# A change to a kernel

A Trainium2 kernel in raw Bass. Each change is traced through the code before it is run; then its result is given, and at the end why.

## The inputs

From the reference program:

~~~python
D_MODEL = 1024
BATCH = 1
SEQ = 256
DEPTH = 2
CHUNK = 64
Q_BLOCK = 128
EPS = 1e-6
POOL_WIDTH = D_MODEL // 4
POOL_WINDOWS = (2, 4, 8, 16)
POOL_GROUPS = len(POOL_WINDOWS)
POOL_GROUP_DIM = POOL_WIDTH // POOL_GROUPS
FOX_HEAD_DIM = 64
FOX_WIDTH = D_MODEL - POOL_WIDTH
FOX_HEADS = FOX_WIDTH // FOX_HEAD_DIM
SB_WIDTH = D_MODEL // 2
SB_HEAD_DIM = 64
SB_HEADS = SB_WIDTH // SB_HEAD_DIM
MLSTM_WIDTH = D_MODEL - SB_WIDTH
MLSTM_HEADS = 4
MLSTM_HEAD_DIM = MLSTM_WIDTH // MLSTM_HEADS
CONV_WIDTH = 4
D_FF = 7 * D_MODEL // 2
N_EXPERTS = 8
TOP_K = 2
EXPERT_ROWS = 128
EVEN_IN = POOL_WIDTH + 3 * FOX_WIDTH + FOX_HEADS
ODD_IN = 3 * SB_WIDTH + 4 * MLSTM_WIDTH + 2 * MLSTM_HEADS
kernel_name = 'hybrid_pool_fox_stickbreak_mlstm_moe_trunk'
F32 = jnp.float32
_drawn_inputs = setup_inputs
def setup_inputs(seed: int = 0) -> dict:
    key = jax.random.key(seed)
    ks = jax.random.split(key, 24)
    n_even = (DEPTH + 1) // 2
    n_odd = DEPTH // 2
    def dense(k, shape, fan_in):
        return jax.random.normal(k, shape, F32) * fan_in ** -0.5
    def gain(k, shape):
        return 1.0 + 0.1 * jax.random.normal(k, shape, F32)
    return {
        'x': jax.random.normal(ks[0], (BATCH, SEQ, D_MODEL), F32),
        'norm_mix_g': gain(ks[1], (DEPTH, D_MODEL)),
        'norm_ffn_g': gain(ks[2], (DEPTH, D_MODEL)),
        'norm_final_g': gain(ks[3], (D_MODEL,)),
        'ev_w_in': dense(ks[4], (n_even, D_MODEL, EVEN_IN), D_MODEL),
        'ev_b_forget': jax.random.uniform(ks[5], (n_even, FOX_HEADS), F32, 1.0, 6.0),
        'ev_pool_w': dense(ks[6], (n_even, POOL_GROUPS, POOL_GROUP_DIM, POOL_GROUP_DIM), POOL_GROUP_DIM),
        'ev_pool_scale': gain(ks[7], (n_even, POOL_WIDTH)),
        'ev_w_out': dense(ks[8], (n_even, D_MODEL, D_MODEL), D_MODEL),
        'ffn_w_gate': dense(ks[9], (n_even, D_MODEL, D_FF), D_MODEL),
        'ffn_w_up': dense(ks[10], (n_even, D_MODEL, D_FF), D_MODEL),
        'ffn_w_down': dense(ks[11], (n_even, D_FF, D_MODEL), D_FF),
        'od_w_in': dense(ks[12], (n_odd, D_MODEL, ODD_IN), D_MODEL),
        'od_b_igate': 0.1 * jax.random.normal(ks[13], (n_odd, MLSTM_HEADS), F32),
        'od_b_fgate': jax.random.uniform(ks[14], (n_odd, MLSTM_HEADS), F32, 3.0, 6.0),
        'od_conv_w': dense(ks[15], (n_odd, CONV_WIDTH, 2 * MLSTM_WIDTH), CONV_WIDTH),
        'od_head_norm_g': gain(ks[16], (n_odd, MLSTM_HEADS, MLSTM_HEAD_DIM)),
        'od_w_out': dense(ks[17], (n_odd, D_MODEL, D_MODEL), D_MODEL),
        'moe_w_router': dense(ks[18], (n_odd, D_MODEL, N_EXPERTS), D_MODEL),
        'moe_w_gate': dense(ks[19], (n_odd, N_EXPERTS, D_MODEL, D_FF), D_MODEL),
        'moe_w_up': dense(ks[20], (n_odd, N_EXPERTS, D_MODEL, D_FF), D_MODEL),
        'moe_w_down': dense(ks[21], (n_odd, N_EXPERTS, D_FF, D_MODEL), D_FF),
    }
def setup_inputs(seed=0):
    import zlib
    import numpy as np
    out = dict(_drawn_inputs(seed))
    spreads = {}
    factors = {'od_b_igate': 200.0}
    for name, (base, spread) in spreads.items():
        noise = np.random.default_rng([zlib.crc32(name.encode()), seed]).standard_normal(out[name].shape)
        drawn = base * np.exp(spread * noise) if base else spread * noise
        out[name] = __import__('jax').numpy.asarray(drawn.astype(out[name].dtype))
    for name, factor in factors.items():
        out[name] = (out[name] * factor).astype(out[name].dtype)
    return out
~~~

## The kernel

This version passes the check below. Parts that the changes do not touch are left out, as marked.

~~~python
from contextlib import ExitStack
import numpy as np
import concourse.bass as bass
from concourse import mybir
F32 = mybir.dt.float32
F32R = mybir.dt.float32r
I32 = mybir.dt.int32
ALU = mybir.AluOpType
ACT = mybir.ActivationFunctionType
AX = mybir.AxisListType.X
P = 128
SEQ = 256
T = SEQ // P
DM = 1024
DK = DM // P
# ... lines 16 to 18 left out
HD = 64
# ... lines 20 to 22 left out
TAPS = 4
D_FF = 7 * DM // 2
FC = 512
NCH = D_FF // FC
NE = 8
GRP = 32
NG = 3
SLOTS = NG * GRP
NQ = P // GRP
NOVER = (2 * SEQ) // (SLOTS + 1)
NITEM = NE + NOVER
# ... lines 34 to 36 left out
SPLITS = 3
# ... lines 38 to 43 left out
N_FFN = N_WO0 + WO_PIECES
# ... lines 45 to 48 left out
PARTS = ((0, 2048), (2048, 1536))
WIDTHS = tuple(width // NQ for _, width in PARTS)
DPAIRS = tuple(width // (2 * P) for _, width in PARTS)
RING = 14 * PIECE
FULLS = 23
MASKED = -1e30
ARENA = 12288
S_COLS = 720
C_ID = 0
# ... lines 58 to 62 left out
C_IOTA = 896
# ... lines 64 to 66 left out
C_BAND = C_SLOTNO + 16
# ... lines 68 to 76 left out
def constants():
# ... lines 78 to 91 left out
    for g, w in enumerate(POOL_WINDOWS):
        band = np.where((ti <= to) & (ti > to - w), 1.0 / np.minimum(to + 1, w), 0.0) - (ti == to)
        for b, blk in enumerate((band[:P, :P], band[:P, P:], band[P:, P:])):
            at = C_BAND + (3 * g + b) * P
# ... lines 96 to 101 left out
        self.uses = {}
    def fill(self, name, bank, signals=1):
        self.count[bank] += 1
        self.signals[bank] += signals
        self.uses[name] = (bank, self.count[bank], self.signals[bank])
# ... lines 107 to 111 left out
EVEN_JOBS = [EVEN_COLUMNS[c] for c in (1, 4, 7, 2, 5, 8, 3, 6, 9, 0)]
ODD_JOBS = [ODD_COLUMNS[c] for c in (0, 2, 4, 1, 3, 5) + tuple(range(6, ODD_PIECES))]
# ... lines 114 to 124 left out
FFN_ORDER = []
# ... lines 126 to 130 left out
def ends_a_fill(key):
    kind, c, h = key
# ... lines 133 to 136 left out
EXPERT_ORDER = [(kind, part, k) for part in range(len(PARTS)) for kind in "gu" for k in range(DK)]
EXPERT_ORDER += [("d", part, m) for part in range(len(PARTS)) for m in range(DPAIRS[part])]
EXPERT_PIECES = len(EXPERT_ORDER)
assert EXPERT_PIECES == 2 * FULLS
def piece_size(key):
    kind, part, _ = key
# ... lines 143 to 149 stand in the diff
        if at == RING:
            at, turn = 0, turn + 1
        assert at + piece_size(key) <= RING
        places.append((turn, at))
# ... lines 154 to 156 left out
PLACES = ring_places()
TURNS = PLACES[-1][0] + 1
FIRST_TURN = sum(turn == 0 for turn, _ in PLACES)
def held_before(j):
    turn, at = PLACES[j]
    before = (turn - 1) % TURNS
# ... lines 163 to 170 stand in the diff
        for i in range(4):
            banks.fill(("norm", j, i), i)
    banks.fill("vectors", 7)
# ... lines 174 to 230 left out
    for h in range(ML_H):
        banks.fill(("ml_t", h), h % 2)
    norm(3)
# ... lines 234 to 256 stand in the diff
    uses, bank_fills_per_item, bank_signals_per_item = plan_banks()
    with ExitStack() as ctx:
        def sb(name, shape, dt=F32):
            return ctx.enter_context(nc.sbuf_tensor(name, shape, dt))
        def sem(name):
            return ctx.enter_context(nc.semaphore(name))
        bank = [ctx.enter_context(nc.psum_tensor(f"bank{b}", [P, 512], F32)) for b in range(8)]
        s_filled = [sem(f"filled{b}") for b in range(8)]
        s_drained = [sem(f"drained{b}") for b in range(8)]
# ... lines 266 to 271 left out
        expert_used = [sem(f"expert_used{q}") for q in range(NQ)]
        def ps(use):
            return bank[uses[use][0]][:, :]
        def filled(use, item=0):
            b, _, n = uses[use]
            return s_filled[b], n + item * bank_signals_per_item[b]
        def drained(use, item=0):
            b, n, _ = uses[use]
            return s_drained[b], n + item * bank_fills_per_item[b]
        def fill_sem(use):
            return s_filled[uses[use][0]]
        def drain_sem(use):
            return s_drained[uses[use][0]]
        def open_bank(pe, use, item=0):
            b, n, _ = uses[use]
            if n > 1:
                pe.wait_ge(s_drained[b], n - 1 + item * bank_fills_per_item[b])
# ... lines 289 to 293 left out
        mix_h_at = nc.sbuf_base - DK * SEQ * 4
        mix_l = sb("mix_l", [P, DK, SEQ], F32R)
        assert nc.sbuf_base == ring_at + RING * 4
        ring = nc.alloc_sbuf_tensor_at("ring", [P, RING], F32, offset=ring_at)
# ... lines 298 to 303 stand in the diff
        vec_rows = sb("vec_rows", [V_ALL, P])
        vec = sb("vec", [P, V_ALL])
        few_rows = sb("few_rows", [16, SEQ])
        w_small = sb("w_small", [P, DK, S_ALL])
# ... lines 308 to 315 left out
        s_cols = sb("s_cols", [P, S_COLS])
        arena = sb("arena", [P, ARENA])
# ... lines 318 to 323 stand in the diff
            size = int(np.prod(shape))
            v = region[:, at:at + size]
# ... lines 326 to 330 left out
        def layout(region, *parts):
            at, out = 0, []
            for shape in parts:
                out.append(view(region, at, *shape))
                at += int(np.prod(shape))
            taken[0] = max(taken[0], at)
            return out
# ... lines 338 to 340 left out
        _, f_silu, f_v = layout(arena, (16, SEQ), (2, SEQ), (2, SEQ))
        sq, sk, sv, mk_in, mqk, mv, sb_l, sb_sp, sb_w, ml_r, ml_f = layout(
            arena, (4, SEQ), (4, SEQ), (T, 512), (4, SEQ), (8, SEQ), (T * ML_H, 129), (2, 384), (3, 384), (4, 384),
            (ML_H, SEQ), (2, SEQ))
        assert taken[0] <= ARENA
        ml_e = sb_sp
# ... lines 347 to 356 stand in the diff
            s_cols, (T, FOX_H), (T, FOX_H), (T, FOX_H), (T, FOX_H), (T, FOX_H), (FOX_H, T), (FOX_H, T), (FOX_H, T),
            (T, 2 * ML_H), (T, ML_H), (T, ML_H), (T, ML_H), (T, ML_H), (T, ML_H), (ML_H, T), (ML_H, T), (ML_H, T),
            (ML_H, T), (ML_H, T))
        (r_log, r_cmp, r_eq, r_rank, r_sel, r_max, r_e, r_sum, r_gate, r_pos, r_cnt, r_over, r_more, r_oc, r_pick,
# ... lines 361 to 365 left out
        ident = cst[:, C_ID:C_ID + P]
# ... lines 367 to 381 left out
        ht_high = sem("ht_high")
        mix_high = sem("mix_high")
# ... lines 384 to 389 stand in the diff
        hn_ready = sem("hn_ready")
        dve_step = sem("dve_step")
# ... lines 392 to 423 left out
        sel_ready = sem("sel_ready")
# ... lines 425 to 434 left out
        def used(n):
# ... lines 436 to 444 left out
            key = FFN_ORDER[n - N_FFN]
            fill = ends_a_fill(key)
            if fill is not None:
                return filled(fill)
            return ffn_piece_used, FFN_COUNTED.index(key) + 1
        def split_done(n):
# ... lines 451 to 463 stand in the diff
                    eng.wait_ge(expert_used[q], pieces)
        def make_high(act, n):
# ... lines 466 to 468 left out
            nc.scalar.activation(high[:, n % SPLITS, :], raw[:, raw_slot(n), :], ACT.Copy).then_inc(high_ready, 1)
        def make_low(dve, n):
            dve.wait_ge(high_ready, n + 1)
            nc.vector.tensor_tensor(low[:, n % SPLITS, :], raw[:, raw_slot(n), :], high[:, n % SPLITS, :].bitcast(F32),
                                    ALU.subtract).then_inc(split_ready, 1)
        class Steps:
            def __init__(self, eng, s):
                self.eng, self.s, self.n = eng, s, 0
            def mark(self, ins):
                self.n += 1
                ins.then_inc(self.s, 1)
                return self.n
            def wait(self, n):
                self.eng.wait_ge(self.s, n)
            def done(self, ins):
                self.wait(self.mark(ins))
        def job_target(job):
            _, what, idx = job
            def pairs(b):
                return b[:, :].rearrange("p (c n) -> p c n", c=2)
            cols = slice(idx * SEQ, (idx + 1) * SEQ)
# ... lines 490 to 500 left out
            dst = {"q": fq, "k": fk, "sq": sq, "sk": sk, "mq": mq_in, "mk": mk_in}[what]
# ... lines 502 to 505 left out
        def _(sp):
# ... lines 507 to 522 left out
            def expert_piece(wt, j):
                kind, part, k = EXPERT_ORDER[j]
                dst = ring[:, PLACES[j][1]:PLACES[j][1] + piece_size(EXPERT_ORDER[j])]
                if kind == "d":
                    first = PARTS[part][0] // P + 2 * k
                    return dst.rearrange("p (k f) -> p k f", k=2), columns(wt, 0, first, first + 2, DM)
                return dst.rearrange("p (k f) -> p k f", k=1), columns(wt, PARTS[part][0], k, k + 1, PARTS[part][1])
            def load_expert(wt, j):
                dst, src = expert_piece(wt[EXPERT_ORDER[j][0]], j)
# ... lines 532 to 573 left out
            n_items = sp.value_load(route_i[0:1, 0:1], min_val=NE, max_val=NITEM)
# ... lines 575 to 584 left out
        def _(pe):
# ... lines 586 to 776 left out
            for j, key in enumerate(FFN_ORDER):
                kind, c, h = key
# ... lines 779 to 872 left out
            for h in range(ML_H):
# ... lines 874 to 878 left out
                last.then_inc(fill_sem(use), 1)
# ... lines 880 to 887 left out
            open_bank(pe, "rank")
            rk = ps("rank")
            mm(rk[:, 0:NE], u_inc, r_sel[:, 0, :], start=True, stop=True)
            mm(rk[:, NE:2 * NE], ones, r_sel[:, 0, :], start=True, stop=False)
# ... lines 892 to 997 stand in the diff
            steps = Steps(act, act_step)
            def high_parts(first, count=1):
                for n in range(first, first + count):
                    make_high(act, n)
            def mix_high_part(chunk, use, scale=1.0):
                act.wait_ge(*filled(use))
                fn(mix_h[:, chunk, :], ps(use)[:, 0:SEQ], ACT.Copy, scale=scale).then_inc(mix_high, 1)
            def squares(j, added=None):
                for t in range(T):
                    for n in (2 * t, 2 * t + 1) if added else ():
                        act.wait_ge(*drained(added + (n,)))
                    fn(hn[:, t, :], x[:, t, :], ACT.Square, accum_out=ssq[:, j, t:t + 1]).then_inc(ssq_ready, 1)
                act.wait_ge(inv_ready, j + 1)
                fn(rstd[:, j, :], inv_ms[:, j, :], ACT.Sqrt).then_inc(rstd_ready, 1)
            def norm_banks(j):
                for i in range(4):
                    act.wait_ge(*filled(("norm", j, i)))
                    fn(ht_h[:, 2 * i:2 * i + 2, :], ps(("norm", j, i)).rearrange("p (k c) -> p k c", k=2),
                       ACT.Copy).then_inc(ht_high, 1)
# ... lines 1017 to 1041 left out
            for n in range(FOX_AFTER + FOX_H + 2):
                if n < len(EVEN_JOBS):
                    if n % 2:
                        act.wait_ge(*filled(("even", n)))
                        dst, scale, shape = job_target(EVEN_JOBS[n])
# ... lines 1047 to 1067 left out
            for j, (kind, c, h) in enumerate(FFN_ORDER):
                if j >= SPLITS:
                    high_parts(N_FFN + j)
                    kind, c, h = FFN_ORDER[j - SPLITS]
                    if kind == "u":
                        silu_pair(c, h)
                    kind, c, h = FFN_ORDER[j - SPLITS - 1] if j > SPLITS else ("", 0, 0)
# ... lines 1075 to 1097 left out
            for n in range(len(ODD_JOBS)):
                if n in ACT_ODD_JOBS:
                    act.wait_ge(*filled(("odd", n)))
                    dst, scale, shape = job_target(ODD_JOBS[n])
# ... lines 1102 to 1106 left out
                if n == CONV_AFTER + 4:
                    act.wait_ge(conv_ready, 8)
                    for half in range(2):
                        v = mqk[:, 4 * half:4 * half + 4, :]
                        fn(v, v, ACT.Silu).then_inc(conv_silu, 1)
            act.wait_ge(*drained("mr"))
            fn(m_em, m_em, ACT.Exp).then_inc(mem_ready, 1)
            for h in range(ML_H + 1):
                if h < ML_H:
                    act.wait_ge(me_in, h + 1)
                    fn(ml_e[:, h % 3, :], ml_e[:, h % 3, :], ACT.Exp).then_inc(me_ready, 1)
# ... lines 1118 to 1125 left out
            fn(m_rstd, m_inv, ACT.Sqrt).then_inc(mh_rstd, 1)
            high_parts(N_WO1 + SPLITS)
            for h in range(ML_H):
# ... lines 1129 to 1158 stand in the diff
                    rows = 2 - half
# ... lines 1160 to 1176 stand in the diff
            with act.Fori(NE, NITEM) as item:
                with act.If(n_items > item):
                    expert_item(item)
# ... lines 1180 to 1182 left out
        def _(pool):
            def load_gain(j, src):
                if j:
                    pool.wait_ge(hn_ready, T * j)
# ... lines 1187 to 1200 left out
            for g in range(4):
                half = slice((g % 2) * HD, (g % 2 + 1) * HD)
# ... lines 1203 to 1205 left out
            def mask_diagonals(v, mask, s):
                blocks = v.rearrange("p (b c) -> p b c", b=3)[:, 0:3:2, :]
                nc.gpsimd.tensor_tensor(blocks, blocks, mask[:, None, :].to_broadcast([P, 2, P]),
                                        ALU.mult).then_inc(s, 1)
# ... lines 1210 to 1218 left out
                if h == 0:
                    load_gain(3, w["norm_ffn_g"][1])
            for h in range(ML_H):
# ... lines 1222 to 1227 stand in the diff
            steps = Steps(dve, dve_step)
            def norm_scale(j):
                dve.wait_ge(ssq_ready, T * (j + 1))
                steps.done(V.tensor_scalar(inv_ms[:, j, :], ssq[:, j, :], 1.0 / DM, EPS, ALU.mult, ALU.add))
# ... lines 1232 to 1236 left out
                for t in range(T):
                    V.scalar_tensor_tensor(hn[:, t, :], x[:, t, :], rstd[:, j, t:t + 1], g_row[:, :], ALU.mult,
                                           ALU.mult).then_inc(hn_ready, 1)
            def norm_banks(j):
                for i in range(4):
                    dve.wait_ge(ht_high, 4 * j + i + 1)
                    V.tensor_tensor(ht_l[:, 2 * i:2 * i + 2, :], ps(("norm", j, i)).rearrange("p (k c) -> p k c", k=2),
                                    ht_h[:, 2 * i:2 * i + 2, :].bitcast(F32), ALU.subtract).then_inc(
                                        drain_sem(("norm", j, i)), 1)
            def copy_rows(use, width):
                rows = use + "_rows"
# ... lines 1248 to 1257 left out
            def drain_job(stage, jobs, n):
                dve.wait_ge(*filled((stage, n)))
                dst, scale, shape = job_target(jobs[n])
                V.tensor_scalar(dst, shape(ps((stage, n))), scale, None, ALU.mult).then_inc(
                    drain_sem((stage, n)), 1)
            def add_to_x(names):
                for n, use in enumerate(names):
                    t, nh = n // 2, n % 2
                    quarter = x[:, t, nh * 512:(nh + 1) * 512]
# ... lines 1267 to 1395 left out
            def conv_chunk(k):
                src = mq_in[:, k, :] if k < 4 else mk_in[:, k - 4, :]
                dst = mqk[:, k, :]
# ... lines 1399 to 1401 left out
                for d in range(1, TAPS):
                    steps.wait(n)
                    ins = V.scalar_tensor_tensor(dst[:, d:], src[:, 0:SEQ - d], tap(TAPS - 1 - d), dst[:, d:],
# ... lines 1405 to 1450 left out
            for h in range(ML_H + 1):
# ... lines 1452 to 1459 left out
                if h:
# ... lines 1461 to 1472 left out
                    last.then_inc(drain_sem(use), 1)
# ... lines 1474 to 1479 left out
            for t in range(T):
# ... lines 1481 to 1483 left out
                V.tensor_tensor(ml_h[:, t, :], ml_h[:, t, :], ml_o[:, t, :], ALU.mult).then_inc(md_ready, 1)
            low_parts(N_WO1 + SPLITS)
            for h in range(ML_H):
                mix_low_part(4 + h, ("ml_t", h), FOX_H // 2 + SB_H // 2 + h + 1, vec[:, V_HEAD + h:V_HEAD + h + 1])
            add_to_x([("wout", 1, n) for n in range(4)])
# ... lines 1489 to 1500 stand in the diff
            dve.wait_ge(*filled("router"))
            V.tensor_copy(r_log, ps("router")[:, 0:T * NE].rearrange("p (t e) -> p t e", t=T)).then_inc(
                drain_sem("router"), 1)
            dve.wait_ge(*drained("router"))
            steps.done(V.tensor_reduce(r_max, r_log, AX, ALU.max))
            V.tensor_tensor(r_e, r_log, r_max.to_broadcast([P, T, NE]), ALU.subtract).then_inc(r_in, 1)
# ... lines 1507 to 1524 left out
            V.tensor_copy(r_cnt[:, 0, :], ps("rank")[:, 2 * NE:3 * NE])
            V.tensor_tensor(r_pos, ps("rank")[:, 0:T * NE].rearrange("p (t e) -> p t e", t=T), r_sel,
# ... lines 1527 to 1536 stand in the diff
            steps.done(V.tensor_tensor_scan(r_oc, ones[:, 0:NE], r_over, 0.0, ALU.mult, ALU.add))
            steps.done(V.tensor_scalar(r_eidf[:, 0:1], r_oc[:, NE - 1:NE], float(NE), None, ALU.add))
            steps.done(V.tensor_tensor(r_oc, r_oc, r_over, ALU.subtract))
# ... lines 1540 to 1545 left out
            for table, values_of in ((pos_i, r_pos), (gate_i, r_gate)):
# ... lines 1547 to 1553 left out
                steps.done(V.tensor_reduce(table[:, NE:NE + NEXTRA, :], prod, AX, ALU.add))
            steps.done(V.tensor_tensor(r_pick, r_pick, cst[:, None, C_EID:C_EID + NE].to_broadcast([P, NEXTRA, NE]),
                                       ALU.mult))
# ... lines 1557 to 1591 stand in the diff
                V.scalar_tensor_tensor(hn[:, t, :], x[:, t, :], rstd[:, 4, t:t + 1], g_row[:, :], ALU.mult,
                                       ALU.mult).then_inc(out_ready, 1)
# ... lines 1594 to 1611 left out
~~~

## The check

Each version is built for the chip and then run in the instruction-level simulator with its race detector on. The run must end, and the outputs must be finite and agree with the reference within bounds. A version can fail by a data race, a semaphore race, a deadlock, NaN or inf, wrong values, a read of memory that it has not written, or a refusal by the build. The simulator fills memory that was never written with NaN and refuses most reads of bytes that still belong to an earlier tile. The race detector takes semaphore waits and drains, with what follows from them, as order. Queue order serves between TensorE's matmuls and transposes, except in the row-tile case below; on another engine it does not order a compute instruction's write after an earlier compute instruction's read, whatever the distance. It also counts as data races, when nothing orders them, two engines on one PSUM bank and 32-partition quadrant, reads included; two matmuls from different row tiles of one tiling mode into one bank and quadrant; and two Pool instructions in which different Q7 cores both read or both write the same 16 partitions, the cores being counted from each operand's start partition. A wait on an engine's compute instruction covers its earlier compute instructions. Most reads of SBUF or PSUM bytes last written under another tensor's name are refused, padding included.

## Change 1, to the kernel above

~~~diff
--- before.py
+++ after.py
@@ -143,7 +143,9 @@
     return PIECE if kind == "d" else PARTS[part][1]
 def ends_a_product(key):
     kind, part, k = key
-    return k == (DPAIRS[part] if kind == "d" else DK) - 1
+    if kind == "d":
+        return (part, k) == (len(PARTS) - 1, DPAIRS[part] - 1)
+    return k == DK - 1
 def ring_places():
     at, turn, places = 0, 0, []
     for key in EXPERT_ORDER:
@@ -163,8 +165,11 @@
     return max(i for i, (t, a) in enumerate(PLACES)
                if t == before and a < at + piece_size(EXPERT_ORDER[j]) and a + piece_size(EXPERT_ORDER[i]) > at)
 EXPERT_COUNTED = [k for k in EXPERT_ORDER if not ends_a_product(k)]
-TURN_BANKS = {("mt", p, r): 6 + (NG * p + r) % 2 for p in range(len(PARTS)) for r in range(NG)}
-TURN_AT = 2
+DN = DM // NQ
+DOWN_ORDER = (2, 0, 1)
+DOWN_BANKS = {0: 6, 1: 7, 2: 2}
+FIRST_ITEMS = NE // 2
+GATHERED = FIRST_ITEMS * SLOTS
 def plan_banks():
     banks = Banks()
     def norm(j):
@@ -234,23 +239,21 @@
     banks.fill("router_rows", 5)
     banks.fill("router", 4)
     banks.fill("rank", 5)
-    for half in range(2):
-        banks.fill(("gather0", half), 6 + half)
+    for k in range(DK):
+        banks.fill(("gather", 0, k), k)
+    for k in range(DK):
+        banks.fill(("gather", 1, k), 6 + k % 2)
     before = list(banks.count), list(banks.signals)
     for half in range(2):
-        banks.fill(("sgt", half), 6 + half)
+        banks.fill(("sgt", half), 7)
     for part in range(len(PARTS)):
         for r in range(NG):
             banks.fill(("mg", part, r), r, NQ)
             banks.fill(("mu", part, r), NG + r, NQ)
-            banks.fill(("mt", part, r), TURN_BANKS["mt", part, r])
-    for part in range(len(PARTS)):
-        for r in range(NG):
-            banks.fill(("md", part, r), NG * part + r, NQ)
-    for half in range(2):
-        banks.fill(("gather", half), 6 + half)
-    for n in range(4):
-        banks.fill(("mc", n), NG + n)
+    for r in range(NG):
+        banks.fill(("md", r), DOWN_BANKS[r], NQ)
+    for q in range(NQ):
+        banks.fill(("mc", q), NG + q)
     per_item = [[a - b for a, b in zip(*pair)] for pair in zip((banks.count, banks.signals), before)]
     return banks.uses, *per_item
 def build_trunk(nc, x_d, w, cst_d, out_d):
@@ -298,6 +301,7 @@
         x = sb("x", [P, T, DM])
         hn = sb("hn", [P, T, DM])
         ht_h = sb("ht_h", [P, DK, SEQ], F32R)
+        ht_at = nc.sbuf_base - DK * SEQ * 4
         ht_l = sb("ht_l", [P, DK, SEQ], F32R)
         cst = sb("cst", [P, C_BAND])
         g_row = sb("g_row", [P, DM])
@@ -318,6 +322,11 @@
         arena_at = nc.sbuf_base - ARENA * 4
         f_act_h = nc.alloc_sbuf_tensor_at("f_act_h", [P, 8, SEQ], F32R, offset=arena_at)
         f_act_l = nc.alloc_sbuf_tensor_at("f_act_l", [P, 8, SEQ], F32R, offset=arena_at + 8 * SEQ * 4)
+        sel_all = nc.alloc_sbuf_tensor_at("sel_all", [P, T, NE * SLOTS], F32R,
+                                          offset=arena_at + (NE + 2) * DK * SLOTS * 4)
+        expert_rows = nc.alloc_sbuf_tensor_at("expert_rows", [P, 2 * DK * SEQ], F32, offset=ht_at)
+        hn_h = ht_h[:, :, :].rearrange("p (t k) c -> p t (k c)", t=T)
+        hn_l = ht_l[:, :, :].rearrange("p (t k) c -> p t (k c)", t=T)
         mq_in = nc.alloc_sbuf_tensor_at("mq_in", [P, 4, SEQ], F32, offset=mix_h_at + 4 * SEQ * 4)
         taken = [0, 0]
         def view(region, at, *shape):
@@ -347,10 +356,10 @@
         ml_w = sb_w
         ml_h = hn[:, :, 0:512]
         ml_o = hn[:, :, 512:1024]
-        xg, sel, sel_q, sgt, m_silu, m_act, m_act_t, y_first, y_e = layout(
-            arena, (DK, SLOTS), (T, SLOTS), (T, NQ * SLOTS), (NG, SEQ), (NG, 512), (NG, 512), (D_FF // P, SLOTS),
-            (NG, 512), (NG, 512))
-        assert taken[0] <= ARENA
+        xg_all, xg, m_act_t, sel, sel_q, sgt = layout(
+            arena, (NE + 1, DK * SLOTS), (DK, SLOTS), (NG, D_FF // P, GRP), (T, SLOTS), (T, NQ * SLOTS), (NG, SEQ))
+        assert taken[0] <= ARENA and T * NE * SLOTS <= NG * D_FF // P * GRP
+        m_silu, m_act, y_e = layout(expert_rows, (NG, 512), (NG, 512), (NG, DN))
         taken[0] = 0
         (fu, fe, flf, fnlf, fcum, fmax, fsum, finv, mu, me, ml_lf, m_rn_f, m_an, m_em, m_den, m_rden, m_ssq, m_inv,
          m_rstd) = layout(
@@ -384,6 +393,16 @@
         fact_high = sem("fact_high")
         fact_ready = sem("fact_ready")
         down_begun = sem("down_begun")
+        hn_high = sem("hn_high")
+        hn_split = sem("hn_split")
+        all_sel_ready = sem("all_sel_ready")
+        past_xg_zero = sem("past_xg_zero")
+        xg_ready = sem("xg_ready")
+        over_sel_ready = sem("over_sel_ready")
+        over_gathered = sem("over_gathered")
+        over_xg_ready = sem("over_xg_ready")
+        gated_ready = sem("gated_ready")
+        turned_ready = sem("turned_ready")
         ssq_ready = sem("ssq_ready")
         inv_ready = sem("inv_ready")
         rstd_ready = sem("rstd_ready")
@@ -451,13 +470,13 @@
             return split_ready, n + 1
         def product(key):
             kind, part, _ = key
-            return ("m" + kind, part)
+            return ("md", DOWN_ORDER[-1]) if kind == "d" else ("m" + kind, part, NG - 1)
         def expert_landed(j, item):
             return expert_full[j % FULLS], 16 * (j // FULLS + 1) + item * (16 * EXPERT_PIECES // FULLS)
         def wait_expert_used(eng, j, item):
             key = EXPERT_ORDER[j]
             if ends_a_product(key):
-                eng.wait_ge(*filled(product(key) + (NG - 1,), item))
+                eng.wait_ge(*filled(product(key), item))
             else:
                 pieces = nc.sync.snap(len(EXPERT_COUNTED) * item + EXPERT_COUNTED.index(key) + 1)
                 for q in range(NQ):
@@ -892,106 +911,127 @@
             mm(rk[:, NE:2 * NE], u_inc, r_sel[:, 1, :], start=False, stop=True)
             mm(rk[:, 2 * NE:3 * NE], ones, r_sel[:, 0, :], start=True, stop=False)
             mm(rk[:, 2 * NE:3 * NE], ones, r_sel[:, 1, :], start=False, stop=True).then_inc(fill_sem("rank"), 1)
-            def tiled(products, part, key, lhs, rhs, first, width, item):
-                last_piece = ends_a_product(key)
-                for r in range(NG):
-                    use = products + (r,)
-                    if first:
-                        open_bank(pe, use, item)
-                    for q in range(NQ):
-                        ins = mm(ps(use)[q * GRP:(q + 1) * GRP, 0:width], lhs(r, q), rhs(q), start=first,
-                                 stop=last_piece)
-                        if last_piece:
-                            ins.then_inc(fill_sem(use), 1)
-                        elif r == NG - 1:
-                            ins.then_inc(expert_used[q], 1)
             def expert_gate_up(j, item):
                 key = EXPERT_ORDER[j]
                 kind, part, k = key
                 width = WIDTHS[part]
                 at = PLACES[j][1]
+                weights = ring[:, at:at + NQ * width].rearrange("p (b q i) -> p q b i", q=NQ, i=GRP)
                 pe.wait_ge(*expert_landed(j, item))
-                tiled(product(key), part, key, lambda r, q: xg[:, k, r * GRP:(r + 1) * GRP],
-                      lambda q: ring[:, at + q * width:at + (q + 1) * width], k == 0, width, item)
+                for r in range(NG):
+                    use = ("m" + kind, part, r)
+                    if k == 0:
+                        open_bank(pe, use, item)
+                    for q in range(NQ):
+                        ins = mm(ps(use)[q * GRP:(q + 1) * GRP, 0:width], xg[:, k, r * GRP:(r + 1) * GRP],
+                                 weights[:, q, :, :], start=k == 0, stop=k == DK - 1)
+                        if k == DK - 1:
+                            ins.then_inc(fill_sem(use), 1)
+                        elif r == NG - 1:
+                            ins.then_inc(expert_used[q], 1)
             def expert_down(j, item):
                 key = EXPERT_ORDER[j]
                 _, part, m = key
                 at = PLACES[j][1]
                 first = PARTS[part][0] // P + 2 * m
+                ends = ends_a_product(key)
                 pe.wait_ge(*expert_landed(j, item))
-                tiled(product(key), part, key, lambda r, q: m_act_t[:, first + q % 2, r * GRP:(r + 1) * GRP],
-                      lambda q: ring[:, at + (q % 2) * DM + q // 2 * 512:at + (q % 2) * DM + q // 2 * 512 + 512],
-                      m == 0, 512, item)
-            def act_transposes(part, r, item):
-                use = ("mt", part, r)
+                for r in DOWN_ORDER:
+                    use = ("md", r)
+                    if j == 4 * DK:
+                        open_bank(pe, use, item)
+                    for c in range(2):
+                        for q in range(NQ):
+                            ins = mm(ps(use)[q * GRP:(q + 1) * GRP, 0:DN], m_act_t[:, r, first + c, :],
+                                     ring[:, at + c * DM + q * DN:at + c * DM + (q + 1) * DN],
+                                     start=j == 4 * DK and c == 0, stop=ends and c == 1)
+                            if ends and c:
+                                ins.then_inc(fill_sem(use), 1)
+                            elif c and r == DOWN_ORDER[-1]:
+                                ins.then_inc(expert_used[q], 1)
+            def turned_selection(half, item):
+                use = ("sgt", half)
                 open_bank(pe, use, item)
-                pe.wait_ge(*drained(("mu", part, r), item))
-                for j in range(WIDTHS[part] // P):
-                    last = nc.tensor.transpose(ps(use)[:, j * P:(j + 1) * P], m_act[:, r, j * P:(j + 1) * P], ident)
+                for r in ((0, 1), (2,))[half]:
+                    for t in range(T):
+                        at = (r % 2 * T + t) * P
+                        last = nc.tensor.transpose(ps(use)[:, at:at + P], sel_q[:, t, r * P:(r + 1) * P], ident)
                 last.then_inc(fill_sem(use), 1)
-            def turned_selection(item):
+            def gather(half, k):
+                use = ("gather", half, k)
+                open_bank(pe, use)
+                for t in range(T):
+                    for part in (hn_h, hn_l):
+                        last = mm(ps(use)[:, 0:GATHERED], part[:, t, k * P:(k + 1) * P],
+                                  sel_all[:, t, half * GATHERED:(half + 1) * GATHERED],
+                                  start=t == 0 and part is hn_h, stop=t == T - 1 and part is hn_l)
+                last.then_inc(fill_sem(use), 1)
+            def combine(item):
+                for r in DOWN_ORDER:
+                    pe.wait_ge(*drained(("md", r), item))
                 for half in range(2):
-                    use = ("sgt", half)
-                    open_bank(pe, use, item)
-                    for r in ((0, 1), (2,))[half]:
-                        for t in range(T):
-                            at = (r % 2 * T + t) * P
-                            last = nc.tensor.transpose(ps(use)[:, at:at + P], sel_q[:, t, r * P:(r + 1) * P], ident)
-                    last.then_inc(fill_sem(use), 1)
-            def gather(name, item):
-                for half in range(2):
-                    use = (name, half)
-                    open_bank(pe, use, item)
-                    for k in range(4):
-                        for t in range(T):
-                            last = mm(ps(use)[:, k * SLOTS:(k + 1) * SLOTS],
-                                      hn[:, t, (half * 4 + k) * P:(half * 4 + k + 1) * P], sel[:, t, :],
-                                      start=t == 0, stop=t == T - 1)
-                    last.then_inc(fill_sem(use), 1)
-            def combine(item):
-                for r in range(NG):
-                    pe.wait_ge(*drained(("md", 1, r), item))
+                    pe.wait_ge(*drained(("sgt", half), item))
                 for t in range(T):
                     for r in range(NG):
-                        for nh in range(2):
-                            use = ("mc", 2 * t + nh)
-                            if r == 0:
+                        for q in range(NQ):
+                            use = ("mc", q)
+                            if t == 0 and r == 0:
                                 open_bank(pe, use, item)
-                            rows = slice(nh * 2 * GRP, (nh + 1) * 2 * GRP)
-                            last = mm(ps(use), sgt[rows, r, t * P:(t + 1) * P], y_e[rows, r, :], start=r == 0,
-                                      stop=r == NG - 1)
-                            if r == NG - 1:
+                            rows = slice(q * GRP, (q + 1) * GRP)
+                            last = mm(ps(use)[:, t * DN:(t + 1) * DN], sgt[rows, r, t * P:(t + 1) * P], y_e[rows, r, :],
+                                      start=r == 0, stop=r == NG - 1)
+                            if t == T - 1 and r == NG - 1:
                                 last.then_inc(fill_sem(use), 1)
-            def expert_item(item):
-                for half in range(2):
-                    b, n, _ = uses[("gather", half)]
-                    pe.wait_ge(s_drained[b], n - bank_fills_per_item[b] + item * bank_fills_per_item[b])
+            def expert_item(item, first=False):
                 for j, key in enumerate(EXPERT_ORDER):
                     kind, part, k = key
-                    if key == ("g", 0, 1):
-                        turned_selection(item)
-                    for p, before in ((0, "g"), (1, "d")):
-                        if (kind, part) == (before, 1 - p) and TURN_AT <= k < TURN_AT + NG:
-                            act_transposes(p, k - TURN_AT, item)
                     if kind == "d":
-                        if k == 0:
-                            for r in range(NG):
-                                pe.wait_ge(*drained(("mt", part, r), item))
+                        if key == ("d", 0, 0):
+                            pe.wait_ge(turned_ready, 2 * NG * item + NG)
+                        if key == ("d", 1, 0):
+                            pe.wait_ge(turned_ready, 2 * NG * item + 2 * NG)
                         expert_down(j, item)
                     else:
                         expert_gate_up(j, item)
-                pe.wait_ge(sel_ready, item + 2)
-                gather("gather", item)
-                combine(item)
-            pe.wait_ge(sel_ready, 1)
-            gather("gather0", 0)
-            with pe.Fori(0, NE) as item:
+                    if first and j < DK:
+                        gather(1, j)
+                    if key == ("g", 0, 1) and not first:
+                        combine(item - 1)
+                    if key == ("u", 0, 0):
+                        pe.wait_ge(sel_ready, item + 1)
+                        turned_selection(0, item)
+                    if key == ("u", 0, 3):
+                        turned_selection(1, item)
+            def gather_extra(item):
+                pe.wait_ge(over_sel_ready, item - NE + 1)
+                pe.wait_ge(*drained(("md", 1), item - 1))
+                for half in range(2):
+                    if half:
+                        pe.wait_ge(over_xg_ready, 2 * (item - NE) + half)
+                    for k in range(4):
+                        for t in range(T):
+                            last = mm(bank[7][:, k * SLOTS:(k + 1) * SLOTS],
+                                      hn[:, t, (half * 4 + k) * P:(half * 4 + k + 1) * P], sel[:, t, :],
+                                      start=t == 0, stop=t == T - 1)
+                    last.then_inc(over_gathered, 1)
+                pe.wait_ge(over_xg_ready, 2 * (item - NE) + 2)
+            pe.wait_ge(hn_split, 1)
+            pe.wait_ge(all_sel_ready, T)
+            for k in range(DK):
+                gather(0, k)
+            pe.wait_ge(all_sel_ready, 2 * T)
+            pe.wait_ge(xg_ready, 1)
+            expert_item(0, True)
+            with pe.Fori(1, NE) as item:
+                pe.wait_ge(xg_ready, item + 1)
                 expert_item(item)
             pe.wait_ge(route_ready, 1)
             n_items = pe.value_load(route_i[0:1, 0:1], min_val=NE, max_val=NITEM)
             with pe.Fori(NE, NITEM) as item:
                 with pe.If(n_items > item):
+                    gather_extra(item)
                     expert_item(item)
+            combine(n_items - 1)
         @block.scalar
         def _(act):
             fn = nc.scalar.activation
@@ -1129,30 +1169,29 @@
                 mix_high_part(4 + h, ("ml_t", h), vec[:, V_HEAD + h:V_HEAD + h + 1])
             squares(3, ("wout", 1))
             norm_banks(3)
+            act.wait_ge(*filled("router_rows"))
+            act.wait_ge(hn_ready, T * 4)
+            fn(hn_h, hn[:, :, :], ACT.Copy).then_inc(hn_high, 1)
             act.wait_ge(r_in, 1)
             fn(r_e, r_e, ACT.Exp).then_inc(r_exp, 1)
-            def gathered_rows(name, item):
-                for half in range(2):
-                    use = (name, half)
-                    act.wait_ge(*filled(use, item))
-                    fn(xg[:, 4 * half:4 * half + 4, :], ps(use)[:, 0:4 * SLOTS].rearrange("p (k c) -> p k c", k=4),
-                       ACT.Copy).then_inc(drain_sem(use), 1)
+            def gathered_rows(half, k):
+                use = ("gather", half, k)
+                act.wait_ge(*filled(use))
+                fn(xg_all[:, half * FIRST_ITEMS:(half + 1) * FIRST_ITEMS, k * SLOTS:(k + 1) * SLOTS],
+                   ps(use)[:, 0:GATHERED].rearrange("p (i s) -> p i s", i=FIRST_ITEMS), ACT.Copy).then_inc(
+                       drain_sem(use), 1)
             def gate_silu(part, item):
                 for r in range(NG):
                     use = ("mg", part, r)
                     act.wait_ge(*filled(use, item))
+                    if part:
+                        act.wait_ge(*drained(("mu", 0, r), item))
                     fn(m_silu[:, r, 0:WIDTHS[part]], ps(use)[:, 0:WIDTHS[part]], ACT.Silu).then_inc(drain_sem(use), 1)
-            def turned_acts(part, item):
-                blocks = WIDTHS[part] // P
-                first = PARTS[part][0] // P
-                for r in range(NG):
-                    use = ("mt", part, r)
-                    act.wait_ge(*filled(use, item))
-                    dst = m_act_t[:, first:first + NQ * blocks, r * GRP:(r + 1) * GRP]
-                    fn(dst.rearrange("p (i j) c -> p j i c", i=NQ),
-                       ps(use)[:, 0:blocks * P].rearrange("p (j i c) -> p j i c", j=blocks, i=NQ),
-                       ACT.Copy).then_inc(drain_sem(use), 1)
-            def expert_item(item):
+            def expert_item(item, first=False):
+                if first:
+                    for k in range(DK):
+                        gathered_rows(1, k)
+                gate_silu(0, item)
                 for half in range(2):
                     use = ("sgt", half)
                     act.wait_ge(*filled(use, item))
@@ -1160,17 +1199,15 @@
                     fn(sgt[:, 2 * half:2 * half + rows, :],
                        ps(use)[:, 0:rows * SEQ].rearrange("p (r c) -> p r c", r=rows), ACT.Copy).then_inc(
                            drain_sem(use), 1)
-                gate_silu(0, item)
-                turned_acts(0, item)
                 gate_silu(1, item)
-                turned_acts(1, item)
-                for r in range(NG):
-                    use = ("md", 0, r)
+                for r in DOWN_ORDER:
+                    use = ("md", r)
                     act.wait_ge(*filled(use, item))
-                    fn(y_first[:, r, :], ps(use), ACT.Copy).then_inc(drain_sem(use), 1)
-                gathered_rows("gather", item)
-            gathered_rows("gather0", 0)
-            with act.Fori(0, NE) as item:
+                    fn(y_e[:, r, :], ps(use)[:, 0:DN], ACT.Copy).then_inc(drain_sem(use), 1)
+            for k in range(0, DK, 2):
+                gathered_rows(0, k)
+            expert_item(0, True)
+            with act.Fori(1, NE) as item:
                 expert_item(item)
             act.wait_ge(route_ready, 1)
             n_items = act.value_load(route_i[0:1, 0:1], min_val=NE, max_val=NITEM)
@@ -1222,6 +1259,9 @@
                 pool.wait_ge(*drained(("ml_s", h)))
                 mask_diagonals(ml_w[:, h % 4, :], u_inc, mw_masked)
             load_gain(4, w["norm_final_g"])
+            pool.wait_ge(hn_high, 1)
+            nc.gpsimd.tensor_tensor(hn_l, hn[:, :, :], hn_h.bitcast(F32), ALU.subtract).then_inc(hn_split, 1)
+            nc.gpsimd.memset(xg_all[:, NE, :], 0.0).then_inc(past_xg_zero, 1)
         @block.vector
         def _(dve):
             V = nc.vector
@@ -1489,12 +1529,24 @@
             def one_hot(item):
                 for t in range(T):
                     pos = pos_i[:, bass.ds(item, 1), t]
-                    V.tensor_scalar(sel[:, t, :], cst[:, C_IOTA:C_IOTA + SLOTS], pos, None, ALU.is_equal)
                     slot = cst[:, C_IOTA:C_IOTA + SLOTS].rearrange("p (r s) -> p r s", r=NG)
                     last = V.tensor_scalar(sel_q[:, t, :].rearrange("p (r q s) -> p r q s", r=NG, q=NQ),
                                            slot[:, :, None, :].to_broadcast([P, NG, NQ, GRP]), pos,
                                            gate_i[:, bass.ds(item, 1), t], ALU.is_equal, ALU.mult)
                 last.then_inc(sel_ready, 1)
+            def one_hot_extra(item):
+                for t in range(T):
+                    last = V.tensor_scalar(sel[:, t, :], cst[:, C_IOTA:C_IOTA + SLOTS], pos_i[:, bass.ds(item, 1), t],
+                                           None, ALU.is_equal)
+                last.then_inc(over_sel_ready, 1)
+            def one_hot_first(half):
+                items = slice(half * FIRST_ITEMS, (half + 1) * FIRST_ITEMS)
+                for t in range(T):
+                    out = sel_all[:, t, half * GATHERED:(half + 1) * GATHERED]
+                    V.tensor_tensor(out.rearrange("p (i s) -> p i s", i=FIRST_ITEMS),
+                                    cst[:, None, C_IOTA:C_IOTA + SLOTS].to_broadcast([P, FIRST_ITEMS, SLOTS]),
+                                    r_pos[:, t, items, None].to_broadcast([P, FIRST_ITEMS, SLOTS]),
+                                    ALU.is_equal).then_inc(all_sel_ready, 1)
             norm_scale(3)
             norm_banks(3)
             copy_rows("router", NE)
@@ -1527,10 +1579,21 @@
                             ALU.mult).then_inc(drain_sem("rank"), 1)
             dve.wait_ge(*drained("rank"))
             steps.done(V.tensor_scalar(r_pos, r_pos, -1.0, None, ALU.add))
+            one_hot_first(0)
+            one_hot_first(1)
             for t in range(T):
                 V.tensor_copy(pos_i[:, 0:NE, t], r_pos[:, t, :])
                 steps.done(V.tensor_copy(gate_i[:, 0:NE, t], r_gate[:, t, :]))
-            one_hot(0)
+            for k in range(1, DK, 2):
+                use = ("gather", 0, k)
+                dve.wait_ge(*filled(use))
+                V.tensor_copy(xg_all[:, 0:FIRST_ITEMS, k * SLOTS:(k + 1) * SLOTS],
+                              ps(use)[:, 0:GATHERED].rearrange("p (i s) -> p i s", i=FIRST_ITEMS)).then_inc(
+                                  drain_sem(use), 1)
+            for k in range(DK):
+                dve.wait_ge(*drained(("gather", 0, k)))
+            V.tensor_copy(xg.rearrange("p k s -> p (k s)"), xg_all[:, 0, :]).then_inc(xg_ready, 1)
+            dve.wait_ge(all_sel_ready, 2 * T)
             V.tensor_scalar(r_over, r_cnt[:, 0, :], SLOTS + 0.5, None, ALU.is_gt)
             steps.done(V.tensor_scalar(r_more, r_cnt[:, 0, :], 2 * SLOTS + 0.5, None, ALU.is_gt))
             steps.done(V.tensor_tensor(r_over, r_over, r_more, ALU.add))
@@ -1557,35 +1620,60 @@
             steps.done(V.tensor_reduce(r_eidf[:, 1:1 + NEXTRA], r_pick, AX, ALU.add))
             V.tensor_copy(route_i[0:1, 0:1 + NEXTRA], r_eidf[0:1, 0:1 + NEXTRA]).then_inc(route_ready, 1)
             def gated(part, item):
+                width, first = WIDTHS[part], PARTS[part][0] // P
+                blocks = width // GRP
                 for r in range(NG):
                     use = ("mu", part, r)
                     dve.wait_ge(*drained(("mg", part, r), item))
                     dve.wait_ge(*filled(use, item))
-                    V.tensor_tensor(m_act[:, r, 0:WIDTHS[part]], m_silu[:, r, 0:WIDTHS[part]],
-                                    ps(use)[:, 0:WIDTHS[part]], ALU.mult).then_inc(drain_sem(use), 1)
-            def expert_item(item):
-                for half in range(2):
-                    dve.wait_ge(*filled(("sgt", half), item))
-                one_hot(item + 1)
+                    if part:
+                        dve.wait_ge(turned_ready, 2 * NG * item + r + 1)
+                    V.tensor_tensor(m_act[:, r, 0:width], m_silu[:, r, 0:width], ps(use)[:, 0:width],
+                                    ALU.mult).then_inc(drain_sem(use), 1)
+                for r in range(NG):
+                    dve.wait_ge(*drained(("mu", part, r), item))
+                    V.transpose(m_act_t[:, r, first:first + blocks, :].rearrange("p b c -> p (b c)"),
+                                m_act[:, r, 0:width]).then_inc(turned_ready, 1)
+            def add_contributions(item):
+                for q in range(NQ):
+                    use = ("mc", q)
+                    cols = x[:, :, q * DN:(q + 1) * DN]
+                    dve.wait_ge(*filled(use, item))
+                    V.tensor_tensor(cols, cols, ps(use).rearrange("p (t c) -> p t c", t=T), ALU.add).then_inc(
+                        drain_sem(use), 1)
+            def expert_item(item, first=False):
+                if not first:
+                    add_contributions(item - 1)
+                    for half in range(2):
+                        dve.wait_ge(*filled(("sgt", half), item - 1))
+                one_hot(item)
                 gated(0, item)
                 gated(1, item)
-                for r in range(NG):
-                    use = ("md", 1, r)
-                    dve.wait_ge(*drained(("md", 0, r), item))
-                    dve.wait_ge(*filled(use, item))
-                    V.tensor_tensor(y_e[:, r, :], y_first[:, r, :], ps(use), ALU.add).then_inc(drain_sem(use), 1)
-                for n in range(4):
-                    t, nh = n // 2, n % 2
-                    use = ("mc", n)
-                    quarter = x[:, t, nh * 512:(nh + 1) * 512]
-                    dve.wait_ge(*filled(use, item))
-                    V.tensor_tensor(quarter, quarter, ps(use), ALU.add).then_inc(drain_sem(use), 1)
-            with dve.Fori(0, NE) as item:
+            def next_rows(item, first=False):
+                if first:
+                    for k in range(DK):
+                        dve.wait_ge(*drained(("gather", 1, k)))
+                    dve.wait_ge(past_xg_zero, 1)
+                V.tensor_copy(xg.rearrange("p k s -> p (k s)"), xg_all[:, bass.ds(item + 1, 1), :].rearrange(
+                    "p o c -> p (o c)")).then_inc(xg_ready, 1)
+            def rows_extra(item):
+                one_hot_extra(item)
+                for half in range(2):
+                    dve.wait_ge(over_gathered, 2 * (item - NE) + half + 1)
+                    V.tensor_copy(xg[:, 4 * half:4 * half + 4, :],
+                                  bank[7][:, 0:4 * SLOTS].rearrange("p (k s) -> p k s", k=4)).then_inc(over_xg_ready, 1)
+            expert_item(0, True)
+            next_rows(0, True)
+            with dve.Fori(1, NE) as item:
                 expert_item(item)
+                next_rows(item)
             n_items = dve.value_load(route_i[0:1, 0:1], min_val=NE, max_val=NITEM)
+            dve.wait_ge(xg_ready, NE + 1)
             with dve.Fori(NE, NITEM) as item:
                 with dve.If(n_items > item):
+                    rows_extra(item)
                     expert_item(item)
+            add_contributions(n_items - 1)
             V.memset(r_max, 0.0).then_inc(experts_done, 1)
             norm_scale(4)
             for t in range(T):
~~~

### Trace

1. Hunks, in order.
 - `ends_a_product`: only `("d",1,5)` ends a down product.
 - Bank plan: `gather` on banks 0-7, then 6/7; per item `sgt` on 7, `md` on 6, 7, 2 and `mc` on 3-6.
 - `ht_at`, `sel_all`, `expert_rows`, `hn_h`, `hn_l`: aliases over arena and `ht`.
 - Layout: `xg_all`, new `m_act_t`, `m_silu`/`m_act`/`y_e` in `expert_rows`.
 - Ten semaphores.
 - `product`/`wait_expert_used`.
 - PE: strided gate/up weights, down over r, upfront gathers, delayed `combine`, `gather_extra`.
 - ACT: split of `hn`, gather drains, `gate_silu` wait, `y_e` copy.
 - Pool: `hn_l`, zero row.
 - DVE: one-hots, `V.transpose`, contributions one item late, `next_rows`, `rows_extra`.

2. Sizes. Arena parts are 9*768=6912, 768, 3*28*32=2688, 192, 768, 768: total 12096, within 12288. `sel_all` starts at element 10*768=7680, exactly where `m_act_t` starts, and takes 1536 of 2688. `expert_rows` uses 1536+1536+768=3840 of 4096. No SBUF is added.

3. Does the one-item-late `combine` upset the bank counts? Bank 3 per item is mu(0,0), mu(1,0), mc0. PE order is mu0(i), mu1(i), then `combine(i)` at `("g",0,1)` of item i+1, before its mu0 opens at `("u",0,0)`. Bank 6 is md0, mc3; bank 7 is sgt0, sgt1, md1; bank 2 is mg0, mg1, md2. Executed order equals planned order on each. Signals: NQ for mg/mu/md, one for sgt/mc, matching the `then_inc` lines. The delayed fills close here.

4. First item. Gathers (0,k) open banks 0-7; ACT drains k=0,2,4,6 and DVE k=1,3,5,7. Gather (1,0) on bank 6 needs gather (0,6) drained, (1,1) needs (0,7), and (1,2) needs (1,0), drained by ACT's first loop. mg(0,r) opens banks 0-2 after their gathers drain. DVE waits all eight drains before `xg_ready` becomes 1. No cycle.

5. Can ACT overwrite `hn_h` with `m_silu` while gather (1,7) reads it? mg is filled at j=7 before `gather(1,7)` is issued, so that fill alone would be too early. But ACT runs `gathered_rows(1,k)` for all k first, and its wait on the last fill covers the reads. `m_act` writes follow ACT's mg drain; `y_e` follows md. `m_act_t` over `sel_all` is written after a mu fill, later on PE than every gather. Every block read under the new names is written first: blocks 0-15 and 16-27 by the transposes.

6. The `hn` split. ACT waits `filled("router_rows")` and `hn_ready` at 8, then writes `hn_h`; Pool waits `hn_high` and writes `hn_l`. PE's `ht` reads belong to the products that the router_rows fill ends; their exact lines are left out. PE waits `hn_split`. Pool operands are all SBUF; both Pool instructions map cores to the same own partitions. Row 8 of `xg_all` is zeroed and `past_xg_zero` is waited before any dynamic copy, so `next_rows(7)` reads written bytes in bounds.

7. Layout arithmetic. `weights[:, q]` takes column b*128+q*32+i. The result sits at partition q*32+s, column b*32+i. The Trainium skill's VectorE page says the transpose works in independent 32×32 blocks, so partition q*32+i, block b, column s holds hidden unit b*128+q*32+i: natural chunk b. Part 0 has blocks 0-15, part 1 16-27; `first + c` over m=0..7 and 0..5 covers 0-27. Down columns q*256 match `x[:, :, q*DN:...]`. The moving operand is [128,16,32] (or 12) against a flat output of 512 (or 384): counts agree. Whether the `mm` helper takes different ranks is in lines left out.

8. Row tiles. `combine` uses K=32 rows at q*32. Each q writes its own bank 3+q, so no two row tiles share a bank. `start` at t=1, r=0 clears the bank's bits after the t=0 group has ended; by the Trainium skill's PSUM page data stays. The md start is j=32, c=0, once per quadrant; 32 is the first d piece. The four quadrants are independent.

9. WAR on expert buffers. `m_silu` part 1 waits `drained(("mu",0,r))`; item i+1 follows mg fills issued after PE's `turned_ready` at 6i+6. `m_act` part 1 waits `turned_ready` at 6i+r+1, by which time that row's transpose is complete; part 0 of the next item is ordered through PE and ACT. Each transpose first waits `drained(("mu",part,r))`, closing the RAW on DVE. `m_act_t` of the next item waits a mu fill behind the downs. `sel_q` waits both sgt fills of item-1. `sgt` and `y_e` rewrites follow fills that PE issues after `combine(item-1)`.

10. `xg`: DVE rewrites it after `filled` of all mu(1,r), PE's last reads. Values: item 1 waits 2 and `next_rows(0)` gives 2; item 7 waits 8 and `next_rows(6)` gives 8; `next_rows(7)` gives 9, which DVE waits for.

11. Middle-trip cycle check, item 4. DVE waits mc(3), issued by PE after g pieces 0 and 1 of item 4, which need, besides the weights that SP loads, `xg_ready` 5 (given by `next_rows(3)`) and ACT's md(3) drains. Then `one_hot(4)` frees PE at `("u",0,0)`. ACT takes mg, sgt, mg, md in PE's order. No cycle.

12. Extras, item 8. DVE gives `over_sel_ready` 1; PE waits it and the md1 drain on bank 7; half 0 gives `over_gathered` 1, DVE copies, `over_xg_ready` 1 lets half 1 in, and 2 precedes sgt. Item 9 uses 3 and 4. `sel` is rewritten after `over_gathered` 2. The last `combine(n_items - 1)` pairs with DVE's `add_contributions`, and `experts_done` follows them.

13. Ring credit. Non-ending pieces, `("d",0,7)` included, raise `expert_used[q]` once each: at c=1, r=1 for down, r=2 for gate/up. The end piece is waited through `("md",1)`, last in `DOWN_ORDER`, or `(…,NG-1)`. This agrees with `EXPERT_COUNTED`; the SP loop is left out.

14. Precision. A one-hot times high and low parts of `hn` is summed in PSUM, keeping nearly the full value. Selection `r_pos` is ready by `steps.done`; slots beyond 95 match no iota, leaving the overflow to extras. `pos_i` and `route_i` writes are covered by the completed `sel_ready` chain.

15. Weighing: no fault survives. The riskiest new access is ACT's `m_silu` write over `hn_h`, closed by `act.wait_ge(*filled(use))` in `gathered_rows(1, 7)`. The residual risk is a build refusal over the [128,16,32] operand rank, or an unseen line. The forecast is a pass.

Verdict before the run: it passes the check (chance of passing: 80 in 100).

### Result

The version passed the check. It also gave the right result on a Trainium2 chip.

## Why change 1 passed

A near version failed with a data race:

~~~text
RaceCondition: Single-core race (core 0)
WRITE(expert_rows_53) without proper synchronization with prior op READ(expert_rows_53) which is DVE instruction #477, but this WRITE is only synchronized with DVE instructions through #476.
Prior Instruction I-10888 : DVE TensorTensor wait:S[filled3]>=29 out=[dt.float32@expert_rows_53_set+1536:[[4096, 128], [1, 512]]] in=[dt.float32@expert_rows_53_set:[[4096, 128], [1, 512]], dt.float32@bank3_set:[[512, 128], [1, 512]]] op=AluOpType.mult  update:S[drained3]++1
[cut]
~~~

From that version to this one (the hunks that bear on the fault; 7 others are left out):

~~~diff
--- before.py
+++ after.py
@@ -1183,4 +1185,6 @@
                     use = ("mg", part, r)
                     act.wait_ge(*filled(use, item))
+                    if part:
+                        act.wait_ge(*drained(("mu", 0, r), item))
                     fn(m_silu[:, r, 0:WIDTHS[part]], ps(use)[:, 0:WIDTHS[part]], ACT.Silu).then_inc(drain_sem(use), 1)
             def expert_item(item, first=False):
~~~

The change puts `m_silu`, `m_act` and `y_e` into `expert_rows`. Both parts share one `m_silu` row block, as they did before. In the kernel above, `turned_acts(0, item)` made ACT wait for the `mt` fills, which PE issued only after `drained(("mu", part, r), item)`. The change moves the transposes to DVE and removes that wait, so ACT could overwrite `m_silu[:, r]` with part 1 while DVE still reads part 0.

In the near version `gate_silu` waited only for `filled(use, item)` of `("mg", 1, r)`. That bank is opened once ACT itself has drained `("mg", 0, r)`, so nothing in the chain needs DVE's multiply of part 0.

The message names that read. DVE #477 is a TensorTensor with inputs `expert_rows` at offset 0, 512 wide, and bank 3. It writes at +1536 and raises drained3. This is `gated(0, item)` with r = 0: `m_silu[:, 0]` times `("mu", 0, 0)` into `m_act[:, 0]`. The writer is cut from the message; likely it is ACT's part 1 Silu. The order it had reached only #476, one instruction short.

This version adds `if part: act.wait_ge(*drained(("mu", 0, r), item))`. The semaphore waited on is the one that the multiply raises on completion. Completion of the reader, not the filling of the next PSUM bank, is what the write needs.

The rule comes from the check's text and the message: a write must be ordered after another engine's earlier read by semaphore waits or drains, with what follows from them. The pass on the chip is reported.

The trace in hindsight. The forecast was right. Step 9 decided it: "`m_silu` part 1 waits `drained(("mu",0,r))`" is the near version's missing wait. Step 15 ranked another overwrite of the same bytes, `m_silu` over `hn_h`, as riskiest.

Step 14 is false for `pos_i` in "`pos_i` and `route_i` writes are covered by the completed `sel_ready` chain": `one_hot(0)` reads `pos_i` before it raises `sel_ready` for the first time. The copies into `pos_i` are covered by `steps.done` on the `gate_i` copy after each. For `route_i` the step holds, since DVE writes it before `one_hot(0)`; PE and ACT also wait `route_ready` at 1.

Steps 6, 7 and 13 leaned on left-out lines: the `router_rows` products, the `mm` helper and the SP loop. The pass settles the build doubt over the [128,16,32] operand and finds no race or hang in the other two.

To carry over. When two phases of an item reuse one SBUF buffer across engines, check that the second phase's writer waits on a semaphore raised by the first phase's reader, or on one reached through a chain of waits that leads back to that reader; its own PSUM input being filled is not enough unless such a chain stands behind it.
